# A change to a kernel

A Trainium2 kernel in Tile. Each change is traced through the code before it is run; then its result is given, and at the end why.

## The inputs

From the reference program:

~~~python
D_MODEL = 1024
BATCH = 1
SEQ = 512
DEPTH = 1
CHUNK = 64
Q_BLOCK = 128
NORM_EPS = 1e-6
MASK_VALUE = -1e30
TINY = 1e-30
MIX_WIDTH = D_MODEL
HGRN_HEADS = 4
HGRN_WIDTH = MIX_WIDTH // 4
HGRN_KEY_DIM = HGRN_WIDTH // HGRN_HEADS
HGRN_VAL_DIM = HGRN_WIDTH // HGRN_HEADS
POOL_WINDOWS = (2, 4, 8, 16)
POOL_GROUPS = len(POOL_WINDOWS)
POOL_WIDTH = MIX_WIDTH // 4
POOL_GROUP_DIM = POOL_WIDTH // POOL_GROUPS
FOX_HEADS = 8
FOX_WIDTH = MIX_WIDTH // 2
FOX_HEAD_DIM = FOX_WIDTH // FOX_HEADS
IN_WIDTHS = (HGRN_WIDTH, HGRN_WIDTH, HGRN_WIDTH, HGRN_WIDTH,
             POOL_WIDTH, POOL_WIDTH,
             FOX_WIDTH, FOX_WIDTH, FOX_WIDTH, FOX_WIDTH, FOX_HEADS)
IN_WIDTH = int(sum(IN_WIDTHS))
IN_SPLIT_POINTS = tuple(int(v) for v in np.cumsum(IN_WIDTHS)[:-1])
RWKV_HEAD = 64
RWKV_HEADS = D_MODEL // RWKV_HEAD
RWKV_DIM = RWKV_HEADS * RWKV_HEAD
DECAY_LORA = 64
ICLR_LORA = 64
GATE_LORA = 160
GN_EPS = 64e-5
RWKV_COLS = sum(RWKV_SPLIT)
NSA_HEAD = 64
CONV_W = 3
def setup_inputs(seed=0):
    out = dict(first_inputs(seed))
    for name, value in second_inputs(seed + 1).items():
        if name != "x":
            out[name + "_2"] = value
    return out
def setup_inputs(seed=0):
    import zlib
    import numpy as np
    out = dict(_drawn_inputs(seed))
    spreads = {}
    factors = {'rwkv_a0_2': 2.791, 'rwkv_ln_b_2': 4.801, 'cmp_pos_k_2': 8.0, 'ffn_conv_b_2': 4.124}
    for name, (base, spread) in spreads.items():
        noise = np.random.default_rng([zlib.crc32(name.encode()), seed]).standard_normal(out[name].shape)
        drawn = base * np.exp(spread * noise) if base else spread * noise
        out[name] = __import__('jax').numpy.asarray(drawn.astype(out[name].dtype))
    for name, factor in factors.items():
        out[name] = (out[name] * factor).astype(out[name].dtype)
    return out
~~~

## The kernel

This version passes the check below. Parts that the changes do not touch are left out, as marked.

~~~python
from contextlib import ExitStack
import concourse.bass as bass
import concourse.tile as tile
from concourse import mybir
F32 = mybir.dt.float32
F32R = mybir.dt.float32r
I32 = mybir.dt.int32
U8 = mybir.dt.uint8
AF = mybir.ActivationFunctionType
ALU = mybir.AluOpType
AX = mybir.AxisListType
PSUM = bass.MemoryType.PSUM
T = 512
D = 1024
NT = T // 128
KD = D // 128
EPS = 1e-6
BIG = 1e30
WB = 2
class Prog:
    def __init__(self, tc, ctx, args, out, dbg=None):
        self.tc, self.nc, self.a, self.out = tc, tc.nc, args, out
        self.dbg = dbg or {}
        self.const = ctx.enter_context(tc.tile_pool(name="const", bufs=1))
        self.sb = ctx.enter_context(tc.tile_pool(name="sb", bufs=1))
        self.dram = ctx.enter_context(tc.tile_pool(name="dram", bufs=1, space=bass.MemoryType.DRAM))
        self.ph = None
        self.ps = ctx.enter_context(tc.tile_pool(name="ps", bufs=1, space=PSUM))
    def F(self, name, dt=F32, tag="F"):
        return self.ph.tile([128, T], dt, tag=tag, name=name, bufs=self.bufs[tag])
    def S(self, name, shape, dt=F32, bufs=4):
        return self.sb.tile(list(shape), dt, tag="S_" + name, name=name, bufs=bufs)
    def C(self, shape, dt, name):
        return self.ph.tile(list(shape), dt, tag="C_" + name, name=name, bufs=1)
    def P(self, tag, name, bufs=2, shape=(128, 512)):
        return self.ps.tile(list(shape), F32, tag=tag, name=name, bufs=bufs)
    def affine(self, out, src, pattern, op, fill, base, cm):
        self.nc.gpsimd.affine_select(out=out, in_=src, pattern=pattern, compare_op=op, fill=fill, base=base, channel_multiplier=cm)
    def consts(self):
        nc, const = self.nc, self.const
        z = const.tile([128, 128], F32, name="zer")
        nc.gpsimd.memset(z, 0.0)
        o = const.tile([128, 128], F32, name="onesq")
        nc.gpsimd.memset(o, 1.0)
        self.zero, self.one = z, o
        self.ident = const.tile([128, 128], F32, name="ident")
        self.affine(self.ident, z, [[1, 128]], ALU.not_equal, 1.0, 0, -1)
        blk = const.tile([128, 128], F32, name="blk")
        nc.gpsimd.memset(blk, 0.0)
        nc.gpsimd.memset(blk[0:64, 0:64], 1.0)
        nc.gpsimd.memset(blk[64:128, 64:128], 1.0)
        self.blkr = const.tile([128, 128], F32R, name="blkr")
        nc.vector.tensor_copy(self.blkr, blk)
        self.eps = const.tile([128, 1], F32, name="eps")
        nc.vector.memset(self.eps, EPS)
        self.one1 = o[:, 0:1]
    def columns(self, items, name):
        nc = self.nc
        n = sum(r for _, _, r in items)
        st = self.F("vs" + name)[:, 0:128]
        if any(r * 128 != ap.shape[0] for _, ap, r in items):
            nc.gpsimd.memset(st, 0.0)
        r0 = 0
        offs = {}
        for key, ap, r in items:
            full = ap.shape[0] // 128
            nc.sync.dma_start(out=st[r0:r0 + full, :], in_=ap[0:full * 128].rearrange("(k p) -> k p", p=128))
            rem = ap.shape[0] - full * 128
            if rem:
                nc.sync.dma_start(out=st[r0 + full:r0 + full + 1, 64:64 + rem], in_=ap[full * 128:].unsqueeze(0))
            offs[key] = (r0, r)
            r0 += r
        pt = self.P("pb", "pv" + name)
        nc.tensor.transpose(pt[:, 0:n], st[0:n, :], self.ident[0:n, 0:n])
        t = self.C([128, n], F32, "vt" + name)
        nc.vector.tensor_copy(t, pt[:, 0:n])
        for key, (r, c) in offs.items():
            self.col[key] = t[:, r:r + c]
    def split(self, raw, shape):
        wh = self.sb.tile(list(shape), F32R, tag="wh", name="wh", bufs=WB)
        wl = self.sb.tile(list(shape), F32R, tag="wl", name="wl", bufs=WB)
        self.nc.scalar.activation(wh, raw, AF.Copy)
        self.nc.vector.tensor_tensor(wl, raw, wh.bitcast(F32), op=ALU.subtract)
        return wh, wl
    def wF(self, w, c0, n=128, r0=0, kt=KD):
        raw = self.sb.tile([128, kt, 128], F32, tag="wr", name="wr", bufs=WB)
        if n < 128:
            self.nc.gpsimd.memset(raw, 0.0)
        self.nc.sync.dma_start(out=raw[:, :, 0:n], in_=w[r0:r0 + kt * 128, c0:c0 + n].rearrange("(k p) n -> p k n", p=128))
        return self.split(raw, [128, kt, 128])
    def wT(self, w, r0, c0s, kt=4, n=256):
        raw = self.sb.tile([128, kt, n], F32, tag="wr", name="wrt", bufs=WB)
        o = 0
        for c0, m in c0s:
            self.nc.sync.dma_start(out=raw[:, :, o:o + m], in_=w[r0:r0 + kt * 128, c0:c0 + m].rearrange("(k p) n -> p k n", p=128))
            o += m
        return self.split(raw, [128, kt, n])
    def mm3(self, out, lh, ll, rh, rl, first, last):
        mm = self.nc.tensor.matmul
        mm(out, lhsT=lh, rhs=rh, start=first, stop=False)
        mm(out, lhsT=lh, rhs=rl, start=False, stop=False)
        mm(out, lhsT=ll, rhs=rh, start=False, stop=last)
    def projF(self, w, X, c0, n=128):
        wh, wl = self.wF(w, c0, n)
        p = self.P("pj", "pj")
        for k in range(KD):
            self.mm3(p, wh[:, k], wl[:, k], X[0][k], X[1][k], k == 0, k == KD - 1)
        return p
    def projT(self, w, X, c0s):
        p = [self.P("pj", "pt") for _ in range(2)]
        for kh in range(2):
            wh, wl = self.wT(w, kh * 512, c0s)
            for t in range(NT):
                o = p[t // 2].rearrange("p (a b) -> p a b", b=256)[:, t % 2]
                for k in range(4):
                    kk = kh * 4 + k
                    ts = slice(t * 128, t * 128 + 128)
                    self.mm3(o, X[0][kk][:, ts], X[1][kk][:, ts], wh[:, k], wl[:, k], kk == 0 and t % 2 == 0, kk == KD - 1 and t % 2 == 1)
        return [q.rearrange("p (a b) -> p a b", b=256) for q in p]
    def rstd(self, ss, n, name):
        g = self.nc.gpsimd
        s = self.S("rs0", [128, 1])
        g.tensor_tensor(s, ss[:, 0:1], ss[:, 1:2], op=ALU.add)
        r = self.S("rstd", [128, 1])
        g.tensor_scalar(r, s, 1.0 / n, EPS, op0=ALU.mult, op1=ALU.add)
        r2 = self.S("rstd2", [128, 1])
        g.tensor_tensor(r2, r, self.mhalf, op=ALU.pow)
        return r2
    def bcast(self, g, name):
        t = self.sb.tile([128, D], F32, tag="gb", name=name, bufs=2)
        self.nc.sync.dma_start(out=t, in_=g.to_broadcast([128, D]))
        return t
    def load_x(self, src, t):
        x = [self.F("x") for _ in range(2)]
        for h in range(2):
            self.nc.sync.dma_start(out=x[h], in_=src[t * 128:(t + 1) * 128, h * 512:(h + 1) * 512])
        return x
    def norm_begin(self, g):
        gb = self.bcast(g, "gpre")
        hh = self.sb.tile([128, KD, T], F32R, tag="hh", name="hh", bufs=1)
        hl = self.sb.tile([128, KD, T], F32R, tag="hl", name="hl", bufs=1)
        return gb, hh, hl
    def norm_block(self, N, t, x, tag="pb"):
        nc = self.nc
        gb, hh, hl = N
        ss = self.S("ss", [128, 2])
        for c in range(2):
            sq = self.F("sq")
            nc.scalar.activation(sq, x[c], AF.Square, accum_out=ss[:, c:c + 1])
        r = self.rstd(ss, D, "pre")
        for q in range(2):
            xn = self.F("xn")
            nc.vector.scalar_tensor_tensor(xn, x[q], r, gb[:, q * 512:(q + 1) * 512], op0=ALU.mult, op1=ALU.mult)
            p = self.P(tag, "ptr").rearrange("p (a b) -> p a b", b=128)
            for k in range(4):
# ... lines 156 to 161 left out
    def norm_end(N):
        return [N[1][:, k] for k in range(KD)], [N[2][:, k] for k in range(KD)]
    def hl(self, src, name, eng_l=None, tag="F"):
        h = self.F(name + "h", F32R, tag)
        l = self.F(name + "l", F32R, tag)
        self.nc.scalar.activation(h, src, AF.Copy)
        (eng_l or self.nc.vector).tensor_tensor(l, src, h.bitcast(F32), op=ALU.subtract)
        return h, l
    def blocksum(self, sq, ps):
        h, l = self.hl(sq, "bs", self.nc.gpsimd)
        self.nc.tensor.matmul(ps, lhsT=self.blkr, rhs=h, start=True, stop=False)
        self.nc.tensor.matmul(ps, lhsT=self.blkr, rhs=l, start=False, stop=True)
    def outproj(self, w, kt, X, src, g, dst, N=None):
        nc = self.nc
        gb = self.bcast(g, "gpost")
        tags = ["pj", "pa", "pb", "pc"]
        y = [[self.P(tags[t], f"y{h}") for h in range(2)] for t in range(NT)]
        last = WB
        def step(k, t, wh, wl):
            xh, xl = X(k)
            ts = slice(t * 128, (t + 1) * 128)
            for h in range(2):
                hs = slice(h * 512, (h + 1) * 512)
                self.mm3(y[t][h], xh[:, ts], xl[:, ts], wh[:, hs], wl[:, hs], k == 0, k == kt - 1)
        keep = []
        for k in range(kt):
            raw = self.sb.tile([128, D], F32, tag="wr", name="wo", bufs=WB)
            nc.sync.dma_start(out=raw, in_=w[k * 128:(k + 1) * 128, :])
            wh, wl = self.split(raw, [128, D])
            if k < kt - last:
                for t in range(NT):
                    step(k, t, wh, wl)
            else:
                keep.append((k, wh, wl))
        for t in range(NT):
            x = self.load_x(src, t)
            for k, wh, wl in keep:
                step(k, t, wh, wl)
            ss = self.S("ss", [128, 2])
            for h in range(2):
                jk = self.F("jk")
                nc.scalar.activation(jk, y[t][h], AF.Square, accum_out=ss[:, h:h + 1])
            r = self.rstd(ss, D, "post")
            for h in range(2):
                yn = self.F("yn")
                nc.vector.scalar_tensor_tensor(yn, y[t][h], r, gb[:, h * 512:(h + 1) * 512], op0=ALU.mult, op1=ALU.mult)
                nc.vector.tensor_tensor(x[h], x[h], yn, op=ALU.add)
                nc.sync.dma_start(out=dst[t * 128:(t + 1) * 128, h * 512:(h + 1) * 512], in_=x[h])
            if N is not None:
                self.norm_block(N, t, x, tags[t])
    def silu_gate(self, p, name):
        s = self.F("sg" + name)
        self.nc.scalar.activation(s, p, AF.Sigmoid)
        self.nc.vector.tensor_tensor(s, p, s, op=ALU.mult)
        return s
    def hgrn_masks(self):
# ... lines 218 to 228 left out
        for l in range(8):
            m = self.C([128, 128], U8, f"hm{l}")
            lo, hi = (0.0, 1.0) if l == 0 else (float(1 << (l - 1)), float(1 << l))
            a = self.F("mxa")[:, 0:128]
            nc.vector.tensor_scalar(a, xf, lo, None, op0=ALU.is_ge)
            nc.vector.scalar_tensor_tensor(m, xf, hi, a, op0=ALU.is_lt, op1=ALU.mult)
            self.hm.append(m)
    def log_sigmoid(self, out, z, n, tmp):
        nc = self.nc
        nc.scalar.activation(tmp, z, AF.Abs)
        nc.scalar.activation(tmp, tmp, AF.Exp, scale=-1.0)
        nc.scalar.activation(tmp, tmp, AF.Ln, bias=self.one1[0:n])
        nc.vector.scalar_tensor_tensor(out, z, 0.0, tmp, op0=ALU.min, op1=ALU.subtract)
    def hgrn_pair(self, p, q, k, zf, V):
# ... lines 243 to 252 left out
        for l in range(8):
# ... lines 254 to 261 left out
            else:
                L = 1 << (l - 1)
                nb = T // (2 * L)
                v = lambda x: x.rearrange("p (n l) -> p n l", l=2 * L)
                d = self.F("hgd")
                nc.vector.tensor_tensor(v(d), v(b), v(b)[:, :, L - 1:L].to_broadcast([128, nb, 2 * L]), op=ALU.subtract)
                e = self.F("hge")
                nc.scalar.activation(v(e)[:, :, 0:L], v(d)[:, :, 0:L], AF.Exp, scale=-1.0)
# ... lines 270 to 274 left out
            for h in range(2):
                ps = self.P("pa", "hgs")
                r = slice(64 * h, 64 * h + 64)
                for c in range(NT):
                    cs = slice(c * 128, c * 128 + 128)
                    nc.tensor.matmul(ps[:, cs], lhsT=kx[r, cs], rhs=qx[r, cs], start=True, stop=True)
                w = lambda x: x.rearrange("p (c t) -> p c t", t=128)
                nc.vector.copy_predicated(w(acc[h]), self.hm[l].unsqueeze(1).to_broadcast([128, NT, 128]), w(ps))
# ... lines 283 to 295 left out
        for c in range(NT - 1):
            nc.tensor.transpose(pk[:, c], kb[:, c * 128:c * 128 + 128], self.ident)
        kt = self.F("hgkT").rearrange("p (c t) -> p c t", t=128)
        nc.vector.tensor_copy(kt[:, 0:NT - 1], pk[:, 0:NT - 1])
        o = self.P("pc", "hgo")
        St = None
        for c in range(NT):
            cs = slice(c * 128, c * 128 + 128)
            for h in range(2):
                r = slice(64 * h, 64 * h + 64)
                vh = V[c // 2][:, c % 2, (2 * p + h) * 64:(2 * p + h) * 64 + 64]
                nc.tensor.matmul(o[r, cs], lhsT=vh, rhs=acc[h][:, cs], start=True, stop=(c == 0))
                if c:
                    nc.tensor.matmul(o[r, cs], lhsT=St[r, :], rhs=qb[r, cs], start=False, stop=True)
# ... lines 310 to 322 left out
        sq = self.F("hgsq")
# ... lines 324 to 394 left out
    def fox_consts(self):
        nc = self.nc
        self.mb = self.C([128, 512], F32, "mb")
        nc.gpsimd.memset(self.mb, 0.0)
        self.affine(self.mb, self.mb, [[-1, 512]], ALU.is_ge, BIG, 384, 1)
        s = self.ph.tile([128, 1024], F32, tag="V", name="selt", bufs=2)
        s = s[0:16].rearrange("p (h m) -> p h m", m=128)
        nc.gpsimd.memset(s, 0.0)
        self.affine(s, s, [[1, 8], [0, 128]], ALU.not_equal, 1.0, 0, -1)
        self.affine(s, s, [[1, 8], [0, 128]], ALU.not_equal, 1.0, 8, -1)
        self.sel = self.C([16, 8, 128], F32R, "sel")
        nc.vector.tensor_copy(self.sel, s)
# ... lines 407 to 416 left out
        lo = self.F("flo", F32R)[0:8]
# ... lines 418 to 420 left out
    def fox_head(self, h, Q, K, V, o, odd):
        nc = self.nc
        PTh = self.ph.tile([128, 1664], F32R, tag="PT", name="PTh", bufs=4)
        PTl = self.ph.tile([128, 1664], F32R, tag="PT", name="PTl", bufs=4)
# ... lines 425 to 450 left out
    def fold(self, out, p, odd, cols=None):
        nc = self.nc
        t = self.F("fold")
        lo, hi = slice(0, 64), slice(64, 128)
        a, b = (hi, lo) if odd else (lo, hi)
        nc.scalar.activation(t[a], p[b], AF.Copy)
        nc.vector.tensor_tensor(out[a], p[a], t[a], op=ALU.add)
    def block1(self):
        nc, a = self.nc, self.a
        w = a["w_in"][0]
        N = self.norm_begin(a["pre_norm_g"])
        for t in range(NT):
            self.norm_block(N, t, self.load_x(a["x"][0], t))
        X = self.norm_end(N)
# ... lines 465 to 485 left out
        V = [self.ph.tile([128, 2, 8, 2, 64], F32R, tag="V", name="V", bufs=2) for _ in range(2)]
# ... lines 487 to 498 left out
        for j in range(4):
            pq = self.projF(w, X, 1536 + 128 * j)
            Q = self.stacks(pq, "Q", False, -0.125)
            pk = self.projF(w, X, 2048 + 128 * j)
            K = self.stacks(pk, "K", True)
# ... lines 504 to 515 left out
        M = [], []
        for j, c0 in enumerate([768, 896, 1280, 1408, 3072, 3200, 3328, 3456]):
            g = self.silu_gate(self.projF(w, X, c0), "g")
            nc.vector.tensor_tensor(g, g, mixed[j], op=ALU.mult)
            h, l = self.hl(g, "mx", nc.gpsimd)
            M[0].append(h)
            M[1].append(l)
        N = self.norm_begin(a["norm_mix_pre_2"])
        self.outproj(a["w_out"][0], KD, lambda k: (M[0][k], M[1][k]), a["x"][0], a["post_norm_g"], self.x1, N)
        return self.norm_end(N)
    def rwkv_consts(self):
# ... lines 527 to 550 left out
        self.scr = [[self.dram.tile([2 * 33280], F32, name=f"scr{i}{g}") for i in range(2)] for g in range(2)]
        self.scn = [self.dram.tile([2 * 33280], F32, name=f"scn{g}") for g in range(2)]
# ... lines 553 to 556 left out
        self.oad = self.dram.tile([D, T], F32, name="oad")
    @staticmethod
    def plane(d, e):
        return d.rearrange("(e c q) -> e c q", e=2, c=8)[e, :, 0:4096].rearrange("c (p u) -> p c u", u=64)
    @staticmethod
    def diag(d):
        return d.rearrange("(b r) -> b r", r=1040)[:, 0:1024].rearrange("b (j u) -> b j u", u=64)[:, :, 0:16]
    def mix(self, p, m, tag="F"):
        t = self.F("mixd", tag=tag)
        self.nc.scalar.activation(t, p, AF.Identity, scale=self.omu[:, m:m + 1])
        self.nc.vector.scalar_tensor_tensor(t[:, 1:], p[:, :T - 1], self.col["mu"][:, m:m + 1], t[:, 1:], op0=ALU.mult, op1=ALU.add)
        return t
    def rwkv_lora(self, w, X):
        nc = self.nc
        m = self.mix(self.projF(w, X, 3072), 24)
        nc.scalar.activation(m[0:64], m[0:64], AF.Tanh)
        self.wx = self.F("wx", F32R, "lo")
        self.ax = self.F("ax", F32R, "lo")
        lo, hi = slice(0, 64), slice(64, 128)
        nc.scalar.activation(self.wx[lo], m[lo], AF.Copy)
        nc.scalar.activation(self.ax[hi], m[hi], AF.Copy)
        nc.vector.tensor_tensor(self.wx[hi], m[lo], self.wx[lo].bitcast(F32), op=ALU.subtract)
        nc.vector.tensor_tensor(self.ax[lo], m[hi], self.ax[hi].bitcast(F32), op=ALU.subtract)
        m = self.mix(self.projF(w, X, 3200), 25)
        nc.scalar.activation(m, m, AF.Sigmoid)
        self.gx = self.hl(m, "gx", tag="lo")
        raw = self.sb.tile([128, KD, 128], F32, tag="wr", name="wm", bufs=WB)
        nc.gpsimd.memset(raw, 0.0)
        nc.sync.dma_start(out=raw[:, :, 0:48], in_=w[:, 5920:5968].rearrange("(k p) n -> p k n", p=128))
        nc.sync.dma_start(out=raw[:, :, 64:96], in_=w[:, 3328:3360].rearrange("(k p) n -> p k n", p=128))
        wh, wl = self.split(raw, [128, KD, 128])
        p = self.P("pj", "pj")
        for k in range(KD):
            self.mm3(p, wh[:, k], wl[:, k], X[0][k], X[1][k], k == 0, k == KD - 1)
        m = self.mix(p, 26)
        nc.scalar.activation(m[64:96], m[64:96], AF.Sigmoid)
        self.gt = self.F("gt", F32R, "lo")
        q = [slice(32 * i, 32 * i + 32) for i in range(4)]
        nc.scalar.activation(self.gt[q[0]], m[q[2]], AF.Copy)
        nc.scalar.activation(self.gt[q[2]], m[q[2]], AF.Copy)
        nc.vector.tensor_tensor(self.gt[q[1]], m[q[2]], self.gt[q[2]].bitcast(F32), op=ALU.subtract)
        sg = self.F("sgl")
        nc.scalar.activation(sg[0:48], p[0:48], AF.Sigmoid)
        pt = self.P("pb", "glt")
        for t in range(NT):
            nc.tensor.transpose(pt[:, t * 48:t * 48 + 48], sg[0:48, t * 128:(t + 1) * 128], self.ident[0:48, 0:48])
        self.gates = self.sb.tile([128, NT, 48], F32, tag="gates", name="gates", bufs=1)
        nc.vector.tensor_copy(self.gates, pt[:, 0:NT * 48].rearrange("p (t c) -> p t c", c=48))
    def lora_weights(self, j):
        nc, a = self.nc, self.a
        cs = slice(j * 128, j * 128 + 128)
        w2, a2, g2 = a["rwkv_w2_2"][0], a["rwkv_a2_2"][0], a["rwkv_g2_2"][0]
        raw = self.F("lraw").rearrange("p (i n) -> p i n", i=4)
        for i, src in ((0, w2), (1, a2)):
            for e in range(2):
                nc.sync.dma_start(out=raw[64 * e:64 * e + 64, i], in_=src[:, cs])
        nc.sync.dma_start(out=raw[:, 2], in_=g2[0:128, cs])
        for i in range(3):
            nc.sync.dma_start(out=raw[32 * i:32 * i + 32, 3], in_=g2[128:160, cs])
        h = self.F("lh", F32R, "lp").rearrange("p (i n) -> p i n", i=4)
        l = self.F("ll", F32R, "lp").rearrange("p (i n) -> p i n", i=4)
        nc.scalar.activation(h[:, 0:3], raw[:, 0:3], AF.Copy)
        nc.scalar.activation(h[0:96, 3], raw[0:96, 3], AF.Copy)
        nc.gpsimd.tensor_tensor(l[:, 0:3], raw[:, 0:3], h[:, 0:3].bitcast(F32), op=ALU.subtract)
        nc.gpsimd.tensor_tensor(h[64:96, 3], raw[64:96, 3], h[64:96, 3].bitcast(F32), op=ALU.subtract)
        return h, l
    def rwkv_prep(self, j, r, k, v, L):
        nc, col = self.nc, self.col
        mm = nc.tensor.matmul
        c1 = lambda key: col[key][:, j:j + 1]
        lo, hi = slice(0, 64), slice(64, 128)
        Lh, Ll = L
        p = self.P("pa", "lw")
        mm(p, lhsT=Lh[:, 0], rhs=self.wx, start=True, stop=False)
        mm(p, lhsT=Ll[lo, 0], rhs=self.wx[lo], start=False, stop=True)
        sg = self.F("rsg")
        nc.scalar.activation(sg, p, AF.Sigmoid, bias=c1("w0"))
        p = self.P("pa", "la")
        mm(p, lhsT=Lh[:, 1], rhs=self.ax, start=True, stop=False)
        mm(p, lhsT=Ll[hi, 1], rhs=self.ax[hi], start=False, stop=True)
# ... lines 637 to 644 left out
        nc.scalar.activation(gv, cum, AF.Exp, scale=E5)
        sq = self.F("rsq")
        nc.scalar.activation(sq, k, AF.Square, scale=c1("k_k"))
        p = self.P("pa", "rn")
        self.blocksum(sq, p)
        n2 = self.F("rn2")
        nc.vector.tensor_scalar(n2, p, 1e-24, None, op0=ALU.max)
# ... lines 652 to 664 left out
        self.blocksum(rk, p)
        bon = self.F("rbon", tag="bon")
        nc.vector.tensor_tensor(bon, p, v, op=ALU.mult)
        c4 = lambda x, hf: x[:, hf * 256:(hf + 1) * 256].rearrange("p (c t) -> p c t", t=64)
        st = [[self.F("rst", tag="st").rearrange("p (c x t) -> p c x t", c=4, x=2) for _ in range(2)] for _ in range(2)]
        bk = [self.F("rbk").rearrange("p (c x t) -> p c x t", c=4, x=2) for _ in range(2)]
        for hf in range(2):
            s = st[0][hf]
            nc.vector.scalar_tensor_tensor(s[:, :, 0, 1:64], c4(kk, hf)[:, :, 1:64], -1.0, c4(gi, hf)[:, :, 0:63], op0=ALU.mult, op1=ALU.mult)
            nc.vector.tensor_scalar(s[:, :, 0, 0:1], c4(kk, hf)[:, :, 0:1], -1.0, None, op0=ALU.mult)
            nc.vector.tensor_tensor(s[:, :, 1, :], c4(r, hf), c4(gi, hf), op=ALU.mult)
            nc.sync.dma_start(out=st[1][hf][hi], in_=s[hi])
            for rows, sb, sk in ((lo, 0, 1), (hi, 1, 0)):
                nc.gpsimd.tensor_tensor(bk[hf][rows, :, sb, :], c4(b, hf)[rows], c4(gv, hf)[rows], op=ALU.mult)
                nc.gpsimd.tensor_tensor(bk[hf][rows, :, sk, :], c4(kp, hf)[rows], c4(gv, hf)[rows], op=ALU.mult)
        gc = self.S("gc", [128, 8], bufs=3)
        nc.vector.tensor_copy(gc, gi.rearrange("p (c t) -> p c t", t=64)[:, :, 63])
        nb = self.F("rnb", tag="nb").rearrange("p (c t) -> p c t", t=64)
        ar = self.F("rar", tag="ar").rearrange("p (c t) -> p c t", t=64)
        m = self.cmask
        for hf in range(2):
            cs = slice(4 * hf, 4 * hf + 4)
            for e in range(2):
                own, oth = (lo, hi) if e == 0 else (hi, lo)
                s = st[e][hf]
                p = self.P("pa", "rat").rearrange("p (c x t) -> p c x t", c=4, x=2)
                for c in range(4):
                    mm(p[:, c], lhsT=bk[hf][own, c], rhs=s[own, c], start=True, stop=True)
                nc.vector.tensor_tensor(nb[own, cs], p[own, :, 0, :], m[own, 0:1].to_broadcast([64, 4, 64]), op=ALU.mult)
                nc.vector.tensor_tensor(ar[own, cs], p[own, :, 1, :], m[own, 1:2].to_broadcast([64, 4, 64]), op=ALU.mult)
                nc.vector.tensor_tensor(s[oth], p[oth], m[oth].unsqueeze(1).to_broadcast([64, 4, 2, 64]), op=ALU.mult)
        bkt = [self.F("rbkt", tag="bkt").rearrange("p (c t) -> p c t", t=128) for _ in range(2)]
        for hf in range(2):
            p = self.P("pb", "rbt").rearrange("p (c t) -> p c t", t=128)
            for c in range(4):
                nc.tensor.transpose(p[:, c], bk[hf][:, c].rearrange("p x t -> p (x t)"), self.ident)
            nc.scalar.activation(bkt[hf], p, AF.Copy)
        p = self.P("pb", "rvt").rearrange("p (m h t) -> p m h t", m=4, h=2)
        for i in range(4):
# ... lines 704 to 706 left out
        nc.vector.tensor_scalar(nm, nm, -1.0 / 64, None, op0=ALU.mult)
        sv = [self.F("rsv", tag="sv").rearrange("p (c t) -> p c t", t=64) for _ in range(2)]
        for e in range(2):
            rows = hi if e == 0 else lo
            for x, src in ((0, lo), (1, hi)):
                d = sv[e][rows].rearrange("p (m x) t -> p m x t", x=2)[:, :, x, :]
                nc.vector.tensor_tensor(d, p[src, :, e, :], nm[src, :, e].to_broadcast([64, 4, 64]), op=ALU.add)
        return dict(st=st, nb=nb, ar=ar, bkt=bkt, bon=bon, sv=sv, gc=gc)
    def rwkv_solve(self, j, R):
        nc = self.nc
        mm = nc.tensor.matmul
        nb = R["nb"]
        scn, scr = self.scn[j % 2], self.scr[j % 2]
        for e in range(2):
            nc.sync.dma_start(out=self.plane(scn, e), in_=nb[64 * e:64 * e + 64])
        W = self.F("rW", tag="W")[0:64]
        nc.sync.dma_start(out=W[:, 0:256].rearrange("b (j i) -> b j i", j=16), in_=self.diag(scn))
# ... lines 724 to 726 left out
        U = uu[:, 0:256].rearrange("b (k i) -> b k i", k=16)
# ... lines 728 to 734 left out
        TT = self.F("rTT", tag="TT").rearrange("p (c t) -> p c t", t=64)
        Tm = self.F("rTm", tag="Tm").rearrange("p (c t) -> p c t", t=64)
        for t, src, d in ((TT, U, scr[0]), (Tm, U2, scr[1])):
            nc.sync.dma_start(out=self.diag(d), in_=src)
            for e in range(2):
                nc.sync.dma_start(out=t[64 * e:64 * e + 64], in_=self.plane(d, e))
# ... lines 741 to 744 left out
        for c, r in heads:
            mm(p[r, c], lhsT=nb[r, c], rhs=b4(Tm)[r, c, :, 0:16], start=True, stop=True)
        Z = self.F("rZ", tag="Z").rearrange("p (c t) -> p c t", t=64)
        nc.gpsimd.memset(Z, 0.0)
        nc.vector.tensor_tensor(b4(Z)[:, :, :, 0:16], p, self.m32.unsqueeze(1).to_broadcast([128, 8, 2, 16]), op=ALU.mult)
        p1 = h4(self.P("pa", "rz1"))
        for c, r in heads:
            mm(p1[r, c], lhsT=Z[r, c], rhs=b4(TT)[r, c, :, 16:32], start=True, stop=True)
        p2 = self.P("pb", "rz2")[:, 0:128].rearrange("p (c l) -> p c l", c=8)
        quarters = [(c, slice(64 * e, 64 * e + 32), slice(64 * e + 32, 64 * e + 64)) for c in range(8) for e in range(2)]
        for c, a, _ in quarters:
            mm(p2[a, c], lhsT=TT[a, c, 0:32], rhs=Z[a, c, 0:16], start=True, stop=True)
        d = b4(TT)[:, :, :, 16:32]
        nc.vector.tensor_tensor(d, p1, d, op=ALU.add)
        for e in range(2):
            a = slice(64 * e, 64 * e + 32)
            nc.vector.tensor_tensor(Tm[a, :, 0:16], p2[a], Tm[a, :, 0:16], op=ALU.add)
        p = self.P("pa", "rz")[:, 0:256].rearrange("p (c l) -> p c l", c=8)
        for c, a, b in quarters:
            mm(p[b, c], lhsT=nb[a, c, 32:64], rhs=Tm[a, c, 0:32], start=True, stop=True)
        Z = self.F("rZ", tag="Z").rearrange("p (c t) -> p c t", t=64)
        for e in range(2):
# ... lines 767 to 769 left out
        for c, a, b in quarters:
            mm(p[a, c], lhsT=Z[b, c, 0:32], rhs=TT[b, c, 32:64], start=True, stop=True)
        for e in range(2):
            a = slice(64 * e, 64 * e + 32)
            nc.vector.tensor_copy(TT[a, :, 32:64], p[a])
        R["TT"] = TT
    def rwkv_chain(self, R):
        nc = self.nc
        mm = nc.tensor.matmul
        lo, hi = slice(0, 64), slice(64, 128)
        st, sv, gc, ar, bkt, TT = R["st"], R["sv"], R["gc"], R["ar"], R["bkt"], R["TT"]
        nc.gpsimd.memset(sv[0][lo, 0, :], 0.0)
        nc.gpsimd.memset(sv[1][hi, 0, :], 0.0)
        py = self.P("pc", "ry")
        Sg = None
        both = ((0, lo), (1, hi))
        for c in range(8):
            hf, cc = c // 4, c % 4
            ts = slice(c * 64, c * 64 + 64)
            px = self.P("pb", "rx")[:, 0:64]
            for e, rows in both:
                mm(px[rows], lhsT=st[e][hf][:, cc, 0, :], rhs=sv[e][:, c, :], start=True, stop=True)
            xs = self.S("rxs", [128, 64], bufs=2)
            nc.scalar.activation(xs, px, AF.Copy)
            for e, rows in both:
                mm(py[rows, ts], lhsT=sv[e][:, c, :], rhs=st[e][hf][:, cc, 1, :], start=True, stop=False)
            pa = self.P("pb", "rsa")[:, 0:64]
            for e, rows in both:
                mm(pa[rows], lhsT=TT[rows, c], rhs=xs[rows], start=True, stop=True)
            nc.scalar.activation(sv[0][lo, c, :], pa[lo], AF.Copy)
            nc.vector.tensor_copy(sv[1][hi, c, :], pa[hi])
            for e, rows in both:
                mm(py[rows, ts], lhsT=sv[e][rows, c, :], rhs=ar[rows, c], start=False, stop=True)
            if c == 7:
                break
            pS = self.P("pb", "rS")[:, 0:64]
            for e, rows in both:
                mm(pS[rows], lhsT=bkt[hf][:, cc, rows], rhs=sv[e][:, c, :], start=True, stop=True)
            g = gc[:, c:c + 1]
            Sp = self.S("rSp", [128, 64], bufs=2)
            dst = ((sv[0][lo, c + 1, :], lo), (sv[1][hi, c + 1, :], hi), (Sp, slice(0, 128)))
            for d, rows in dst:
                if Sg is None:
                    nc.vector.tensor_scalar(d, pS[rows], g[rows], None, op0=ALU.mult)
                else:
                    nc.vector.scalar_tensor_tensor(d, pS[rows], g[rows], Sg[rows], op0=ALU.mult, op1=ALU.add)
            Sg = self.S("rSg", [128, 64], bufs=2)
            nc.gpsimd.tensor_scalar(Sg, Sp, gc[:, c + 1:c + 2], 0.0, op0=ALU.mult, op1=ALU.add)
        return py
    def rwkv_post(self, j, y, bon, L):
        nc, col = self.nc, self.col
        mm = nc.tensor.matmul
        c1 = lambda key: col[key][:, j:j + 1]
        sq = self.F("ysq")
        nc.scalar.activation(sq, y, AF.Square)
        p = self.P("pa", "yv")
        self.blocksum(sq, p)
        rs = self.F("yrs")
        nc.scalar.activation(rs, p, AF.Ln, scale=1.0 / 64, bias=self.gneps)
        nc.scalar.activation(rs, rs, AF.Exp, scale=-0.5)
        o = self.F("yo")
        nc.vector.scalar_tensor_tensor(o, y, c1("ln_w"), rs, op0=ALU.mult, op1=ALU.mult)
        nc.vector.scalar_tensor_tensor(o, o, c1("ln_b"), bon, op0=ALU.add, op1=ALU.add)
        p = self.P("pa", "yg")
        Lh, Ll = L
        self.mm3(p, Lh[:, 2], Ll[:, 2], self.gx[0], self.gx[1], True, False)
        mm(p, lhsT=Lh[0:96, 3], rhs=self.gt[0:96], start=False, stop=True)
        nc.vector.tensor_tensor(o, p, o, op=ALU.mult)
        nc.sync.dma_start(out=self.oad[j * 128:(j + 1) * 128, :], in_=o)
    def rwkv(self, w, X):
        self.rwkv_consts()
        self.rwkv_lora(w, X)
        for j in range(8):
            L = self.lora_weights(j)
            r, k, v = [self.mix(self.projF(w, X, i * 1024 + j * 128), i * 8 + j, "M") for i in range(3)]
            R = self.rwkv_prep(j, r, k, v, L)
            self.rwkv_solve(j, R)
            py = self.rwkv_chain(R)
            self.rwkv_post(j, py, R["bon"], L)
    def nsa_consts(self):
        nc, const = self.nc, self.const
        i = self.F("di", I32)
# ... lines 852 to 861 left out
    def compress_in(self, p):
# ... lines 863 to 865 left out
        for g in range(2):
            for x in range(2):
                src = pv[64 * g:64 * g + 64, :, x]
                dst = s[64 * x:64 * x + 64, g, :]
                if x == g:
                    nc.scalar.activation(dst, src, AF.Copy)
                else:
                    nc.vector.tensor_copy(dst, src)
        return s
    def compress(self, st, pos, w1, w2):
# ... lines 876 to 883 left out
        W = []
        for i in range(2):
            raw = self.sb.tile([128, KD, 128], F32, tag="wr", name="cw1", bufs=WB)
            nc.sync.dma_start(out=raw, in_=w1[i * 1024:(i + 1) * 1024].rearrange("(k p) n -> p k n", p=128))
            W.append(raw)
        p = self.P("pc", "chid")
        ph = p[:, 0:128].rearrange("p (a m) -> p a m", a=2)
        hd = self.F("chd")
        pb = self.P("pb", "cpb")
# ... lines 893 to 896 left out
        for a in range(2):
            for jj in range(16):
                rhs = st[a][:, :, jj:jj + 241:8]
                mm(ph[:, a, 0:62].rearrange("p (g n) -> p g n", g=2), lhsT=W[jj // 8][:, jj % 8], rhs=rhs, start=(jj == 0), stop=(jj == 15))
        hv = hd[:, 0:124].rearrange("p (a m) -> p a m", a=2)
        nc.scalar.activation(hv, ph[:, :, 0:62], AF.Gelu_apprx_tanh, bias=bias)
        return hd
    def nsa_compress(self, w, X):
        nc, a = self.nc, self.a
        mm = nc.tensor.matmul
        hid = []
        for c0, s in ((4384, "k"), (4640, "v")):
            st = [self.compress_in(self.projF(w, X, c0 + 128 * i)) for i in range(2)]
            hid.append(self.compress(st, a[f"cmp_pos_{s}_2"][0], a[f"cmp_w1_{s}_2"][0], None))
        w2 = self.F("cw2")
        for i in range(2):
# ... lines 913 to 916 left out
        kc = [self.sb.tile([128, 4, 32], F32R, tag=f"kc{i}", name="kc", bufs=1) for i in range(2)]
# ... lines 918 to 925 left out
        vc = self.sb.tile([32, 4, 2, 64], F32R, tag="vc", name="vc", bufs=1)
# ... lines 927 to 931 left out
    def nsa_values(self, w, X, hf):
        nc = self.nc
        pp = self.projT(w, X, [(5152 + 128 * hf, 128), (5664 + 128 * hf, 128)])
        V = [[self.F("nv", F32R, "sv").rearrange("p (t x d) -> p t x d", t=4, x=2) for _ in range(2)] for _ in range(2)]
        for b in range(2):
            for g in range(2):
                for i in range(2):
                    src = pp[i][:, :, b * 128 + g * 64:b * 128 + g * 64 + 64]
                    dh = V[b][g][:, 2 * i:2 * i + 2, 0]
                    nc.scalar.activation(dh, src, AF.Copy)
                    nc.vector.tensor_tensor(V[b][g][:, 2 * i:2 * i + 2, 1], src, dh.bitcast(F32), op=ALU.subtract)
        return V
    def nsa_group(self, g, Q, K, V):
        nc = self.nc
        mm = nc.tensor.matmul
        lo, hi = slice(0, 64), slice(64, 128)
        tb = [self.F("ntb", tag="bkt") for _ in range(4)]
        tc_ = self.F("ntc").rearrange("p (h i n) -> p h i n", h=4, i=4)
# ... lines 950 to 953 left out
        for i in range(NT):
# ... lines 955 to 1001 left out
            nc.vector.tensor_tensor(rs, rs, gate[:, :, 0:1], op=ALU.mult)
            nc.vector.tensor_tensor(sc[:, 1], sc[:, 1], rs.to_broadcast([128, 4, 32]), op=ALU.mult)
            p = self.P("pb", "nptc")
            for h in range(4):
# ... lines 1006 to 1012 left out
            mm(o, lhsT=lv, rhs=tl, start=False, stop=True)
            for e, own, oth in ((0, lo, hi), (1, hi, lo)):
                t = self.F("nfo")[:, 0:256].rearrange("p (a t) -> p a t", a=2)
                ov = o.rearrange("p (a e t) -> p a e t", a=2, e=2)
# ... lines 1017 to 1019 left out
    def nsa(self, w, X):
        self.nsa_consts()
        self.nsa_compress(w, X)
        self.OB = [self.F("OB", tag=g) for g in ("ar", "TT", "nb", "Tm") for _ in range(2)]
        for hf in range(2):
            ks = self.stacks(self.projF(w, X, 4896 + 128 * hf), "nk", True, tag="st")
            kw = self.stacks(self.projF(w, X, 5408 + 128 * hf), "nk", True, tag="st")
            V = self.nsa_values(w, X, hf)
            for g in range(2):
                Q = []
# ... lines 1030 to 1032 left out
    def block2a(self, X):
        w = self.a["w_in_2"][0]
        self.rwkv(w, X)
        self.nsa(w, X)
        self.obd = self.dram.tile([D, T], F32, name="obd")
        for k in range(KD):
            self.nc.sync.dma_start(out=self.obd[k * 128:(k + 1) * 128, :], in_=self.OB[k])
    def block2b(self, X):
        nc, a = self.nc, self.a
        w = a["w_in_2"][0]
        XA, XB = [], []
        for dst, src in ((XA, self.oad), (XB, self.obd)):
            for k in range(KD):
                t = self.F("xr")
                nc.sync.dma_start(out=t, in_=src[k * 128:(k + 1) * 128, :])
                dst.append(self.hl(t, "xa", nc.gpsimd, "H"))
        XA = [[x[i] for x in XA] for i in range(2)]
        XB = [[x[i] for x in XB] for i in range(2)]
        M = [], []
        for j in range(KD):
            s = []
            for c0 in (0, 1024):
                t = self.F("zg", tag="G")
                nc.scalar.activation(t, self.projF(w, X, 5968 + c0 + 128 * j), AF.Sigmoid)
                s.append(t)
            t, u = s
# ... lines 1059 to 1066 left out
        N = self.norm_begin(a["norm_ffn_pre_2"])
        self.x2 = self.dram.tile([T, D], F32, name="x2")
        self.outproj(a["w_out_2"][0], KD, lambda k: (M[0][k], M[1][k]), self.x1, a["norm_mix_post_2"], self.x2, N)
        return self.norm_end(N)
    def conv(self, p, j):
        nc = self.nc
        w = lambda i: self.col[f"cw{i}"][:, j:j + 1]
        t = self.F("cv")
        nc.scalar.activation(t, p, AF.Identity, scale=w(2), bias=self.col["cb"][:, j:j + 1])
        for i, d in ((1, 1), (0, 2)):
            nc.vector.scalar_tensor_tensor(t[:, d:], p[:, :T - d], w(i), t[:, d:], op0=ALU.mult, op1=ALU.add)
        return t
    def ffn(self, X):
        nc, a = self.nc, self.a
        w = a["ffn_up_2"][0]
        H = []
        for j in range(22):
            g = self.conv(self.projF(w, X, 128 * j), j)
            nc.scalar.activation(g, g, AF.Silu)
            v = self.conv(self.projF(w, X, 2816 + 128 * j), 22 + j)
            nc.gpsimd.tensor_tensor(v, v, g, op=ALU.mult)
            H.append(self.hl(v, "act", nc.gpsimd, "H"))
        self.outproj(a["ffn_down_2"][0], 22, lambda k: H[k], self.x2, a["norm_ffn_post_2"], self.out[0])
    def setup(self):
        nc, a, const = self.nc, self.a, self.const
        pass
        self.ones512 = self.C([128, 512], F32, "ones512")
        nc.vector.memset(self.ones512, 1.0)
        self.seg128 = self.C([128, 512], F32, "seg128")
        nc.vector.memset(self.seg128, 1.0)
        nc.vector.memset(self.seg128.rearrange("p (c t) -> p c t", t=128)[:, :, 0:1], 0.0)
        self.columns([("hgrn_norm_g", a["hgrn_norm_g"][0], 2), ("pool_scale", a["pool_scale"][0], 2)], "a")
        self.foxb = self.C([8, 1], F32, "foxb")
        nc.sync.dma_start(out=self.foxb, in_=a["fox_f_bias"].rearrange("o h -> h o"))
    def setup2(self):
        nc, a, const = self.nc, self.a, self.const
        self.columns([("mu", a["rwkv_mu_2"][0], 27)] + [(k, a[f"rwkv_{k}_2"][0], 8) for k in ("w0", "a0", "k_k", "k_a", "ln_w", "ln_b")]
                     + [("r_k", a["rwkv_r_k_2"][0].rearrange("h d -> (h d)"), 8)], "b")
        self.omu = self.C([128, 27], F32, "omu")
        nc.vector.tensor_scalar(self.omu, self.col["mu"], -1.0, 1.0, op0=ALU.mult, op1=ALU.add)
        self.oka = self.C([128, 8], F32, "oka")
        nc.vector.tensor_scalar(self.oka, self.col["k_a"], -1.0, 1.0, op0=ALU.mult, op1=ALU.add)
    def setup3(self):
        a = self.a
        self.columns([("cw0", a["ffn_conv_w_2"][0, 0], 44), ("cw1", a["ffn_conv_w_2"][0, 1], 44)], "c")
        self.columns([("cw2", a["ffn_conv_w_2"][0, 2], 44), ("cb", a["ffn_conv_b_2"][0], 44)], "d")
    def run(self):
        tc, nc = self.tc, self.nc
        self.x1 = self.dram.tile([T, D], F32, name="x1")
        self.col = {}
        self.mhalf = self.const.tile([128, 1], F32, name="mhalf")
        nc.vector.memset(self.mhalf, -0.5)
        self.consts()
        self.bufs = dict(F=32)
        with tc.tile_pool(name="ph1", bufs=1) as self.ph:
            X = self.block1()
        self.bufs = dict(F=18, st=8, M=6, sv=4, bkt=4, ar=2, TT=2, nb=2, Tm=2, bon=2, Z=2, W=2, lo=5, lp=4)
        with tc.tile_pool(name="ph2", bufs=1) as self.ph:
            self.setup2()
            self.block2a(X)
        self.bufs = dict(F=10, H=48, G=4)
        with tc.tile_pool(name="ph3", bufs=1) as self.ph:
            self.setup3()
            X = self.block2b(X)
            self.ffn(X)
_INS = [
    "x", "lower_bounds", "pre_norm_g", "w_in", "hgrn_norm_g", "fox_f_bias", "pool_w", "pool_scale", "w_out",
    "post_norm_g", "norm_mix_pre_2", "norm_mix_post_2", "norm_ffn_pre_2", "norm_ffn_post_2", "w_in_2",
    "rwkv_mu_2", "rwkv_w0_2", "rwkv_w2_2", "rwkv_a0_2", "rwkv_a2_2", "rwkv_g2_2", "rwkv_k_k_2", "rwkv_k_a_2",
    "rwkv_r_k_2", "rwkv_ln_w_2", "rwkv_ln_b_2", "cmp_pos_k_2", "cmp_w1_k_2", "cmp_w2_k_2", "cmp_pos_v_2",
    "cmp_w1_v_2", "cmp_w2_v_2", "w_branch_rwkv_2", "w_branch_nsa_2", "w_out_2", "ffn_up_2", "ffn_conv_w_2",
    "ffn_conv_b_2", "ffn_down_2",
]
_OUTS = [((1, 512, 1024), "float32")]
def program(tc, args, out, dbg=None):
    with ExitStack() as ctx:
        Prog(tc, ctx, args, out, dbg).run()
def kernel(**inputs):
# ... lines 1145 to 1151 left out
    for name in _INS:
        a = _np.ascontiguousarray(inputs[name])
        arrays[f"in_{name}_dram"] = a
        args[name] = nc.dram_tensor(f"in_{name}_dram", a.shape, _mybir.dt.from_np(a.dtype), kind="ExternalInput").ap()
    outs = []
    for i, (shape, dtype) in enumerate(_OUTS):
        dt = _mybir.dt.from_np(_np.dtype(dtype))
        outs.append(nc.dram_tensor(f"out_{i}_dram", shape, dt, kind="ExternalOutput").ap())
# ... lines 1160 to 1164 left out
~~~

## The check

Each version is built for the chip and then run in the instruction-level simulator with its race detector on. The run must end, and the outputs must be finite and agree with the reference within bounds. A version can fail by a data race, a semaphore race, a deadlock, NaN or inf, wrong values, a read of memory that it has not written, or a refusal by the build. The simulator fills memory that was never written with NaN and refuses most reads of bytes that still belong to an earlier tile. Tile gives a tile its slot at its first write; tiles of one tag take their slots in the order in which the code first writes them, while other ready work may be reordered; a deadlock over slots is found when the kernel is built.

## Change 1, to the kernel above

~~~diff
--- before.py
+++ after.py
@@ -86,13 +86,13 @@
         raw = self.sb.tile([128, kt, 128], F32, tag="wr", name="wr", bufs=WB)
         if n < 128:
             self.nc.gpsimd.memset(raw, 0.0)
-        self.nc.sync.dma_start(out=raw[:, :, 0:n], in_=w[r0:r0 + kt * 128, c0:c0 + n].rearrange("(k p) n -> p k n", p=128))
+        self.nc.scalar.dma_start(out=raw[:, :, 0:n], in_=w[r0:r0 + kt * 128, c0:c0 + n].rearrange("(k p) n -> p k n", p=128))
         return self.split(raw, [128, kt, 128])
     def wT(self, w, r0, c0s, kt=4, n=256):
         raw = self.sb.tile([128, kt, n], F32, tag="wr", name="wrt", bufs=WB)
         o = 0
         for c0, m in c0s:
-            self.nc.sync.dma_start(out=raw[:, :, o:o + m], in_=w[r0:r0 + kt * 128, c0:c0 + m].rearrange("(k p) n -> p k n", p=128))
+            self.nc.scalar.dma_start(out=raw[:, :, o:o + m], in_=w[r0:r0 + kt * 128, c0:c0 + m].rearrange("(k p) n -> p k n", p=128))
             o += m
         return self.split(raw, [128, kt, n])
     def mm3(self, out, lh, ll, rh, rl, first, last):
@@ -127,7 +127,7 @@
         g.tensor_tensor(r2, r, self.mhalf, op=ALU.pow)
         return r2
     def bcast(self, g, name):
-        t = self.sb.tile([128, D], F32, tag="gb", name=name, bufs=2)
+        t = self.sb.tile([128, D], F32, tag="gb", name=name, bufs=1)
         self.nc.sync.dma_start(out=t, in_=g.to_broadcast([128, D]))
         return t
     def load_x(self, src, t):
@@ -186,7 +186,7 @@
         keep = []
         for k in range(kt):
             raw = self.sb.tile([128, D], F32, tag="wr", name="wo", bufs=WB)
-            nc.sync.dma_start(out=raw, in_=w[k * 128:(k + 1) * 128, :])
+            nc.scalar.dma_start(out=raw, in_=w[k * 128:(k + 1) * 128, :])
             wh, wl = self.split(raw, [128, D])
             if k < kt - last:
                 for t in range(NT):
@@ -606,13 +606,13 @@
         nc, a = self.nc, self.a
         cs = slice(j * 128, j * 128 + 128)
         w2, a2, g2 = a["rwkv_w2_2"][0], a["rwkv_a2_2"][0], a["rwkv_g2_2"][0]
-        raw = self.F("lraw").rearrange("p (i n) -> p i n", i=4)
+        raw = self.F("lraw", tag="lr").rearrange("p (i n) -> p i n", i=4)
         for i, src in ((0, w2), (1, a2)):
             for e in range(2):
-                nc.sync.dma_start(out=raw[64 * e:64 * e + 64, i], in_=src[:, cs])
-        nc.sync.dma_start(out=raw[:, 2], in_=g2[0:128, cs])
+                nc.scalar.dma_start(out=raw[64 * e:64 * e + 64, i], in_=src[:, cs])
+        nc.scalar.dma_start(out=raw[:, 2], in_=g2[0:128, cs])
         for i in range(3):
-            nc.sync.dma_start(out=raw[32 * i:32 * i + 32, 3], in_=g2[128:160, cs])
+            nc.scalar.dma_start(out=raw[32 * i:32 * i + 32, 3], in_=g2[128:160, cs])
         h = self.F("lh", F32R, "lp").rearrange("p (i n) -> p i n", i=4)
         l = self.F("ll", F32R, "lp").rearrange("p (i n) -> p i n", i=4)
         nc.scalar.activation(h[:, 0:3], raw[:, 0:3], AF.Copy)
@@ -820,14 +820,14 @@
         nc, col = self.nc, self.col
         mm = nc.tensor.matmul
         c1 = lambda key: col[key][:, j:j + 1]
-        sq = self.F("ysq")
+        sq = self.F("ysq", tag="yt")
         nc.scalar.activation(sq, y, AF.Square)
         p = self.P("pa", "yv")
         self.blocksum(sq, p)
-        rs = self.F("yrs")
+        rs = self.F("yrs", tag="yt")
         nc.scalar.activation(rs, p, AF.Ln, scale=1.0 / 64, bias=self.gneps)
         nc.scalar.activation(rs, rs, AF.Exp, scale=-0.5)
-        o = self.F("yo")
+        o = self.F("yo", tag="yt")
         nc.vector.scalar_tensor_tensor(o, y, c1("ln_w"), rs, op0=ALU.mult, op1=ALU.mult)
         nc.vector.scalar_tensor_tensor(o, o, c1("ln_b"), bon, op0=ALU.add, op1=ALU.add)
         p = self.P("pa", "yg")
@@ -1120,7 +1120,7 @@
         self.bufs = dict(F=32)
         with tc.tile_pool(name="ph1", bufs=1) as self.ph:
             X = self.block1()
-        self.bufs = dict(F=18, st=8, M=6, sv=4, bkt=4, ar=2, TT=2, nb=2, Tm=2, bon=2, Z=2, W=2, lo=5, lp=4)
+        self.bufs = dict(lr=1, yt=3, F=14, st=8, M=6, sv=4, bkt=4, ar=2, TT=2, nb=2, Tm=2, bon=2, Z=2, W=2, lo=5, lp=4)
         with tc.tile_pool(name="ph2", bufs=1) as self.ph:
             self.setup2()
             self.block2a(X)
~~~

### Trace

1. The hunks, in order.
- `wF`: the weight load into `raw` (tag `wr`, `WB` = 2 slots) moves from `nc.sync` to `nc.scalar`.
- `wT`: the same move, with one or more loads into column ranges of `raw`.
- `bcast`: tag `gb`, tile [128, 1024] F32 (4096 bytes per partition), goes from `bufs=2` to `bufs=1`.
- `outproj`: the load of `wo` (tag `wr`) moves to `nc.scalar`.
- `lora_weights`: `lraw` moves from tag `F` to tag `lr`, and its eight loads move to `nc.scalar`.
- `rwkv_post`: `ysq`, `yrs` and `yo` move from tag `F` to tag `yt`.
- `run`: phase 2 gets `lr=1, yt=3, F=14` where it had `F=18`.

2. `wF` and `wT`. Is a DMA from ScalarE legal here? The source and `raw` are both F32, so there is no cast, no accumulate and no transpose. The Trainium skill's page "DMA: Bandwidth & Descriptors" puts plain DMAs issued from ACT on HWDGE, like those from SP. The limit of 65,535 descriptors per engine is far off: [128, 8, 128] has 128 × 8 = 1024 runs over 16 engines, 64 each. In `wF` with `n < 128`, `nc.gpsimd.memset(raw, 0.0)` comes before the DMA over the same bytes; that is a write-after-write dependency which Tile tracks through tile accesses, whatever the issuing engine. The reader `self.nc.scalar.activation(wh, raw, AF.Copy)` sits on the same engine as the issue, yet completion is not implied by issue order; Tile adds the wait on the DMA's semaphore, since the read is a tracked access of the tile.

3. Can the ScalarE queue now block itself? The load for weight tile i+2 needs the `wr` slot of tile i, freed when the `activation` and the `tensor_tensor` of `split` on tile i are done. Both belong to earlier code and neither needs tile i+2. Their own outputs `wh`, `wl` (2 slots each) wait for matmuls of tile i-2. In trips 0 and 1 the slots are free; trip 2 waits on trip 0's `split`; the last trip does likewise. No edge runs from a later load back to an earlier one in these lines.

4. `bcast` with one slot. The question is which `gb` tiles are live together. Its callers are `norm_begin` (`gb = self.bcast(g, "gpre")`) and `outproj` (`gb = self.bcast(g, "gpost")`). Each tile's first write is the DMA `self.nc.sync.dma_start(out=t, in_=g.to_broadcast([128, D]))`, inside `bcast`.
The sequence in `block1`:
- A: `N = self.norm_begin(a["pre_norm_g"])`, read by `norm_block(N, t, ...)` for t = 0..3. Those calls take `x` from `load_x` and need no other `gb` tile. After t = 3, A can be released.
- B: `N = self.norm_begin(a["norm_mix_pre_2"])`, written after A's release. B takes the single slot.
- C: `self.outproj(..., self.x1, N)`, whose second line is `gb = self.bcast(g, "gpost")`. C needs the slot that B holds.

5. When is B released? Its readers are in `norm_block`: `nc.vector.scalar_tensor_tensor(xn, x[q], r, gb[:, q * 512:(q + 1) * 512], ...)`. With this `N`, `norm_block` is called only from within `outproj`, at `self.norm_block(N, t, x, tags[t])`, t = 0..3. Could these reads run before C is written? For t = 0, `x` is loaded, then `scalar_tensor_tensor(yn, y[t][h], r, gb[...])` reads C, then `tensor_tensor(x[h], x[h], yn, op=ALU.add)` updates `x[h]`, and only that updated `x` reaches `norm_block`. So the read of B at t = 0 depends on `x[h]`, which depends on `yn`, which depends on C's data. The same holds for t = 1, 2 and 3.

6. The cycle is then: C's DMA waits for the `gb` slot; the slot waits for the release of B; the release waits for every reader of B, among them `norm_block` at t = 0; that reader waits for `x[h]` with `yn` added; `yn` waits for C's DMA. Can the scheduler escape by writing C before B? The stated order is that tiles of one tag are first written in code order, and `norm_begin` precedes `outproj`, so B is first. Even if C went first, B would be needed at t = 0's `norm_block` while C is still needed for `yn` at t = 1; reordering might defer all of the norm blocks, but code order rules that out anyway. With two slots B and C lived side by side, which is what the old count provided.

7. The same shape in `block2b`: `N = self.norm_begin(a["norm_ffn_pre_2"])` and then `outproj(..., self.x2, N)`. It is the same cycle, met later. The call in `ffn` has `N=None`, so it has just one live `gb` tile and would be fine.

8. `outproj` loads on `nc.scalar`: `wo` is [128, 1024] F32 on both sides of the copy, a plain copy. The last two k values stay in `keep` with `wh`, `wl`, exactly `WB` = 2 slots; the loads of `raw` do not depend on the later ScalarE `Square` work. This closes.

9. `lora_weights`: `lr` has one slot. `raw` is first written by a load and last read by the two `gpsimd.tensor_tensor` subtractions, all within one call. The j+1 load waits only for those. Unwritten rows 96:128 of block 3 are never read: the reads are `raw[0:96, 3]` and `raw[64:96, 3]`. The tile is live alone, so one slot suffices.

10. `rwkv_post`: per j, `ysq`, `yrs` and `yo` take three `yt` slots in turn. `ysq` is last read in `blocksum`'s `hl`, `yrs` by the first `o` operation, and `yo` by the DMA to `oad`. Across j, each slot's reuse waits only on earlier work. No new cycle appears.

11. `F=14` in phase 2: `F` loses four slots, and `lraw` plus the three post tiles leave the tag. The peak of live `F` tiles lies in `rwkv_prep` and `nsa_group`, whose bodies are partly left out, so it cannot be counted. Space: 14 + 1 + 3 = 18 tiles of 2048 bytes, the same as before, and `gb` shrinks by 4096 bytes, so no overflow arises. Keys `lr` and `yt` are used only in phase 2 functions, so no lookup fails in other phases.

12. Weighing. The `gb` cycle stands on printed lines and is certain on every schedule; it lies in phase 1, before any use of `F=14`. The queue moves close on tracked accesses. The uncounted `F` peak is at most a second deadlock, later in the code. The forecast is that slot allocation finds no way to place `gpost` in `block1`'s `outproj`, and the build reports a deadlock.

Verdict before the run: it deadlocks (chance of passing: 2 in 100).

### Result

The version deadlocked.

~~~text
DeadlockException: Deadlock detected!
Tile gpost_2801 (needed by I-2802, InstDMACopy from kernel.py::131) is waiting for a slot of tag 'gb' of pool 'sb' (bufs=1); all of that tag's slots are held by gpre_2797.
Tile wr_3501 (needed by I-3502, InstDMACopy from kernel.py::89) is waiting for a slot of tag 'wr' (without tag= or offset=, a tile's tag is its name) of pool 'sb' (bufs=2); all of that tag's slots are held by wm_3402, wr_3467.
Tile wh_3406 (needed by I-3408, InstActivation from kernel.py::82) is waiting for a slot of tag 'wh' (without tag= or offset=, a tile's tag is its name) of pool 'sb' (bufs=2); all of that tag's slots are held by wh_3324, wh_3365.
If the tiles on a line above must be live at the same time, raise bufs= for their tag or give some of them another tag.
  line 1160, in kernel: with _tile.TileContext(nc) as tc:
~~~

## Trying a fix

Steps 4 to 6 found this fault. The message has gpost_2801 waiting at kernel.py::131 for the only slot of tag gb, held by gpre_2797: tiles C and B of block1. The wr and wh lines are later work stalled behind it. Two gb slots are needed.

~~~diff
--- before.py
+++ after.py
@@ -128,5 +128,5 @@
         return r2
     def bcast(self, g, name):
-        t = self.sb.tile([128, D], F32, tag="gb", name=name, bufs=1)
+        t = self.sb.tile([128, D], F32, tag="gb", name=name, bufs=2)
         self.nc.sync.dma_start(out=t, in_=g.to_broadcast([128, D]))
         return t
~~~

With two slots, gpost is written beside gpre, so the norm blocks inside outproj can run and release both; block2b gets the same cure. Space returns 4096 bytes per partition to gb, and phase 2 still totals 18 tiles of 2048 bytes, so the sum equals the passing kernel's. The open risk is F=14 in rwkv_prep and nsa_group, whose peak rests partly on left-out lines; a deadlock there could have been hidden. Chance of passing: 77 in 100.

The patched version passed the check.

The pass confirms that two `gb` slots remove the deadlock, in `block2b` as well, and that `F=14` builds. It does not test the other hunks one by one, and the patched version was not run on a chip. The patch cures the fault and gives up the 4096 bytes saved. The forecast's "release both" is wrong: the norm blocks release `gpre`, while the `yn` operations are the last readers of `gpost`.

## Why change 1 failed

The deciding rule is the stated one: tiles of one tag are first written in code order, and while all slots of the tag are held, a later one gets a slot only when an earlier one is released. Where the earlier tile's last read depends on data made with the later one, both need a slot at once. The original kernel was protected by `bufs=2` in `bcast`.

On a chip. The build stops while the instructions are being ordered, so no program exists and nothing reaches a chip.

The trace in hindsight. The forecast was right, and steps 4 to 6 decided it. The counts hold: eight loads in `lora_weights`, and 14 + 1 + 3 = 18 tiles. Step 11 left the peak of `F` uncounted because `rwkv_prep` and `nsa_group` are partly left out. The patched version keeps `F=14`, `lr=1`, `yt=3` and the `nc.scalar` loads, so that doubt and steps 2, 3 and 8 to 10 are settled for this check, though only together. Step 7's second cycle, in `block2b`, does not appear in the failing build's message; the patched version does not have it, since `bufs=2` covers it.

To carry over. When a change lowers `bufs` for a tag shared by several helpers, list the tiles of that tag live together across calls; if the first one's last read depends on data made with the second, one slot cannot work.
